# A change to a kernel

A Trainium2 kernel in raw Bass. Each change is traced through the code before it is run; then its result is given, and at the end why.

## The inputs

From the reference program:

~~~python
D_MODEL = 1024
BATCH = 1
SEQ = 256
DEPTH = 1
HEAD_DIM = 64
DIL_GROUPS = ((128, 1), (512, 4), (2048, 16))
N_DIL_GROUPS = 3
DIL_HEADS = 4
MOBA_HEADS = 8
MOBA_BLOCK = 256
MOBA_TOPK = 3
MOBA_Q_CHUNK = 16
N_SELF_HEADS = N_DIL_GROUPS * DIL_HEADS + MOBA_HEADS
REL_BUCKETS = 32
REL_MAX_DIST = 2048
N_MEM = 256
CROSS_HEADS = 4
CROSS_HEAD_DIM = 128
PEER_HEADS = 8
PEER_N_KEYS = 128
PEER_N_EXPERTS = PEER_N_KEYS * PEER_N_KEYS
PEER_KEY_DIM = 256
PEER_TOPK = 16
PEER_TOKEN_CHUNK = 128
RMS_EPS = 1e-6
NEG_INF = -1e30
DIL_WIDTH = N_DIL_GROUPS * 3 * DIL_HEADS * HEAD_DIM
MOBA_WIDTH = 3 * MOBA_HEADS * HEAD_DIM
GATE_WIDTH = 2 * D_MODEL
IN_COLS = DIL_WIDTH + MOBA_WIDTH + GATE_WIDTH
kernel_name = 'hybrid_dilated_moba_peer_layer'
_drawn_inputs = setup_inputs
def setup_inputs(seed: int = 0) -> dict:
    key = jax.random.key(seed)
    ks = jax.random.split(key, 20)
    f32 = jnp.float32
    D = D_MODEL
    def nrm(k, shape, scale):
        return jax.random.normal(k, shape, f32) * scale
    def gain(k, shape):
        return 1.0 + 0.05 * jax.random.normal(k, shape, f32)
    wa = DIL_HEADS * HEAD_DIM
    wb = MOBA_HEADS * HEAD_DIM
    wc = CROSS_HEADS * CROSS_HEAD_DIM
    return {
        'x': nrm(ks[0], (BATCH, SEQ, D), 1.0),
        'mem': nrm(ks[1], (BATCH, N_MEM, D), 1.0),
        'rel_bias': nrm(ks[2], (REL_BUCKETS, N_SELF_HEADS), 0.5),
        'g_mix': gain(ks[3], (DEPTH, D)),
        'w_in': nrm(ks[4], (DEPTH, D, IN_COLS), D ** -0.5),
        'b_gate': nrm(ks[5], (DEPTH, GATE_WIDTH), 0.02),
        'w_branch_a': nrm(ks[6], (DEPTH, wa, D), wa ** -0.5),
        'w_branch_b': nrm(ks[7], (DEPTH, wb, D), wb ** -0.5),
        'w_out': nrm(ks[8], (DEPTH, D, D), D ** -0.5),
        'g_cross': gain(ks[9], (DEPTH, D)),
        'g_mem': gain(ks[10], (DEPTH, D)),
        'w_q_cross': nrm(ks[11], (DEPTH, D, wc), D ** -0.5),
        'w_kv_cross': nrm(ks[12], (DEPTH, D, 2 * wc), D ** -0.5),
        'w_o_cross': nrm(ks[13], (DEPTH, wc, D), wc ** -0.5),
        'g_ffn': gain(ks[14], (DEPTH, D)),
        'w_q_peer': nrm(ks[15], (DEPTH, D, PEER_HEADS * PEER_KEY_DIM), D ** -0.5),
        'peer_sub_keys': nrm(ks[16], (DEPTH, 2, PEER_N_KEYS, PEER_KEY_DIM // 2), (PEER_KEY_DIM // 2) ** -0.5),
        'peer_u': nrm(ks[17], (DEPTH, PEER_N_EXPERTS, D), D ** -0.5),
        'peer_v': nrm(ks[18], (DEPTH, PEER_N_EXPERTS, D), 0.5),
        'g_final': gain(ks[19], (D,)),
    }
def setup_inputs(seed=0):
    import zlib
    import numpy as np
    out = dict(_drawn_inputs(seed))
    spreads = {}
    factors = {'b_gate': 5.849, 'g_cross': 2.932}
    for name, (base, spread) in spreads.items():
        noise = np.random.default_rng([zlib.crc32(name.encode()), seed]).standard_normal(out[name].shape)
        drawn = base * np.exp(spread * noise) if base else spread * noise
        out[name] = jnp.asarray(drawn.astype(out[name].dtype))
    for name, factor in factors.items():
        out[name] = (out[name] * factor).astype(out[name].dtype)
    return out
~~~

## The kernel

This version passes the check below. Parts that the changes do not touch are left out, as marked.

~~~python
from contextlib import ExitStack
import numpy as np
import concourse.bass as bass
from concourse import mybir
ALU = mybir.AluOpType
ACT = mybir.ActivationFunctionType
AX = mybir.AxisListType
F32 = mybir.dt.float32
F32R = mybir.dt.float32r
U32 = mybir.dt.uint32
BF16 = mybir.dt.bfloat16
P = 128
D = 1024
S = 256
TILES = S // P
CHUNKS = D // P
# ... lines 17 to 21 left out
CROSS_HEADS, CROSS_DIM = 4, 128
PEER_HEADS, PEER_KEYS, TOPK = 8, 128, 16
# ... lines 24 to 33 left out
PAIRS = sum(n * w for _, n, w in PAIR_ROWS)
# ... lines 35 to 38 left out
GATE_ORDER = [0, 1, 2, 5, 6, 7, 3, 4]
PANELS = ([f"qkv{j}" for j in range(15)] + [f"gate{j}" for j in GATE_ORDER]
# ... lines 41 to 43 left out
RAW_RING = 2
SPLIT_RING = 3
RING = 8
GROUP = 2
DIAGS = 4
UNITS = TILES * PEER_HEADS
# ... lines 50 to 55 left out
QUERIES_FIRST = 3
BLOCKS = 20
GATHERED_KEYS = PEER_KEYS - BLOCKS
GATHERED = GATHERED_KEYS * PEER_KEYS
CHUNK = 16
LISTED = 2 * CHUNK
# ... lines 62 to 97 stand in the diff
DOWN_BEHIND = {}
# ... lines 99 to 107 stand in the diff
QUERY_SLOTS = QUERY_UNITS * TOPK
BANKS = 4
# ... lines 110 to 113 left out
LOADED_EARLY = {"qkv2": None, "qpeer0": None, "qpeer2": None, "qpeer5": 6, "qpeer6": 7, "qpeer7": 1}
EARLY_BEHIND = {"out1": "qpeer0", "kv0": "qpeer5", "kv1": "qpeer6", "kv2": "qpeer2", "qpeer4": "qpeer7"}
# ... lines 116 to 123 stand in the diff
    for n in range(SLOTS):
# ... lines 125 to 131 stand in the diff
    return buffers, before
BUFFER_OF_SLOT, SLOT_BEFORE = ring_order()
LAST_GIVEN = max(n for n, b in enumerate(BUFFER_OF_SLOT) if b in GIVEN_BACK)
PLACE_OF = {"ocross1": OWN_PLACE, "qpeer0": PANELS.index("qcross0") % SPLIT_RING,
            "qpeer1": PANELS.index("qcross1") % SPLIT_RING}
LAST_PLACE = PANELS.index("ocross0") % SPLIT_RING
PANEL_BEFORE = {"qpeer0": "qcross0", "qpeer1": "qcross1", "qpeer2": "ocross0"}
def split_place(n):
    if PANELS[n] in PLACE_OF:
# ... lines 141 to 146 left out
    before = PANEL_BEFORE.get(name, PANELS[n - SPLIT_RING if n < LAST_SPLIT else n - 1])
# ... lines 148 to 159 left out
def product_order():
    order = []
    def add(name, engine):
        order.append((name, engine))
# ... lines 164 to 228 left out
    for kind in ("qpeer", "qturn", "key_score"):
        for h in range(2):
# ... lines 231 to 240 stand in the diff
        if i in UP_BEHIND and UP_BEHIND[i] % 2:
            add(f"up{UP_BEHIND[i] // 2}", "act")
        if i in LISTS_BEHIND:
            add(f"lists{LISTS_BEHIND[i]}", "dve")
# ... lines 245 to 247 left out
PRODUCTS = product_order()
PLACE = {name: n for n, (name, _) in enumerate(PRODUCTS)}
# ... lines 250 to 253 left out
    before = [other for other, _ in PRODUCTS[:PLACE[name]] if BANK_OF[other] == BANK_OF[name]]
# ... lines 255 to 258 left out
    return sum(1 for other, _ in PRODUCTS[:PLACE[name] + 1] if TAKER[other] == TAKER[name])
def high_count(name):
    return sum(1 for _, e in PRODUCTS[:PLACE[name] + 1] if e == "both")
# ... lines 262 to 265 left out
def build(nc, x_in, mem_in, rel_bias, panels, keys_in, experts, up_in, gain_cols, gain_rows, ident_in,
          onehot_in, mask_in, iota_in, count_in, out):
    with ExitStack() as ctx:
        def sb(name, shape, dt=F32):
            return ctx.enter_context(nc.sbuf_tensor(name, shape, dt))
        def sem(name):
            return ctx.enter_context(nc.semaphore(name))
# ... lines 273 to 275 left out
        with (nc.sbuf_tensor("w_hi", [P, SPLIT_RING, PANEL], F32R) as w_hi,
              nc.sbuf_tensor("w_lo", [P, SPLIT_RING, PANEL], F32R) as w_lo,
              nc.sbuf_tensor("o_hi", [P, CHUNKS, S], F32R) as o_hi,
              nc.sbuf_tensor("o_lo", [P, CHUNKS, S], F32R) as o_lo):
            pass
        late_ring = sb("late_ring", [P, 2 * SPLIT_RING + 2, 2 * D])
        with (nc.sbuf_tensor("h_hi", [P, CHUNKS, S], F32R) as h_hi,
              nc.sbuf_tensor("h_lo", [P, CHUNKS, S], F32R) as h_lo):
            pass
        with nc.sbuf_tensor("rowsT", [P, CHUNKS, S], F32) as rowsT:
# ... lines 286 to 300 left out
        with nc.sbuf_tensor("qpT", [P, 2, 2, S], F32) as qpT:
# ... lines 302 to 318 left out
        root = sb("root", [P, 5, TILES])
        rstd = sb("rstd", [P, 5, TILES])
# ... lines 321 to 327 stand in the diff
        pairs = sb("pairs", [P, 2, PAIRS])
        pairs_rest = sb("pairs_rest", [P, PAIRS])
        top = sb("top", [P, TOPK])
        top_at = sb("top_at", [P, TOPK], U32)
        top_atf = sb("top_atf", [P, TOPK])
        expert_f = sb("expert_f", [P, TOPK])
        expert = sb("expert", [P, 2, TOPK], U32)
        neg_top = sb("neg_top", [P, 1])
# ... lines 336 to 344 left out
        with (nc.sbuf_tensor("arena_below", [P, 5120], F32),
              nc.sbuf_tensor("own_hi", [P, PANEL], F32R) as own_hi,
              nc.sbuf_tensor("own_lo", [P, PANEL], F32R) as own_lo):
            pass
        arena = sb("arena", [P, 22528])
# ... lines 350 to 376 left out
        pick = work[:].rearrange("p (k c) -> p k c", k=TOPK)
        ring = part(0, RING, 2 * D)
        scores = arena[:, 16384:16384 + TILES * PEER_HEADS * 2 * PEER_KEYS]
# ... lines 380 to 400 left out
        by_lists = scores.rearrange("p (u c) -> p u c", u=UNITS)
        def expert_lists(first, last):
            return by_lists[:, 1, first * TOPK:last * TOPK]
        def gate_lists(first, last):
            return by_lists[:, 0, first * TOPK:last * TOPK]
        def expert_rows(u):
# ... lines 407 to 412 stand in the diff
            return qpT[:, h % 2, :, (1 - t) * P:(2 - t) * P]
        def split_parts(n):
            place = split_place(n)
            return (own_hi[:], own_lo[:]) if place == OWN_PLACE else (w_hi[:, place, :], w_lo[:, place, :])
        def raw_panel(n):
            name = PANELS[n]
            if name not in LOADED_EARLY:
                return raw[:, RAW_LOADED.index(name) % RAW_RING, :]
            if name in OVER_ARENA:
                return part(OVER_ARENA[name], PANEL)
            return at_buffer(LOADED_EARLY[name])
# ... lines 424 to 430 left out
        panel_in = [sem(f"panel_in{i}") for i in range(RAW_RING)]
        early_in = {name: sem(f"early_in_{name}") for name in LOADED_EARLY}
        w_hi_ready = sem("w_hi_ready")
        w_lo_ready = sem("w_lo_ready")
# ... lines 435 to 439 left out
        product_ready = sem("product_ready")
# ... lines 441 to 471 left out
        route_step = sem("route_step")
        top_ready = sem("top_ready")
# ... lines 474 to 477 left out
        experts_ready = sem("experts_ready")
# ... lines 479 to 484 left out
        acts_ready = sem("acts_ready")
# ... lines 486 to 491 stand in the diff
        list_step = sem("list_step")
# ... lines 493 to 498 left out
        last_rows_step = sem("last_rows_step")
# ... lines 500 to 515 left out
        FFN = 4
# ... lines 517 to 530 left out
        block = ctx.enter_context(nc.Block())
        @block.sync
        def _(sp):
# ... lines 534 to 552 left out
            for n, name in enumerate(PANELS):
# ... lines 554 to 557 left out
                if name == MEM_AFTER:
                    sp.dma_start(mem_rows, mem_in.rearrange("b (t p) d -> p (b t) d", p=P)).then_inc(mem_loaded, 16)
                if name in EARLY_BEHIND:
                    early = EARLY_BEHIND[name]
                    last_use = "cross_o1_1" if early == "qpeer7" else f"probs_t{SELF_HEADS - 1}"
                    sp.wait_ge(product_ready, PLACE[last_use] + 1)
                    sp.dma_start(raw_panel(PANELS.index(early)), panels[PANELS.index(early)]
                                 ).then_inc(early_in[early], 16)
                if name == LINE_AFTER:
                    sp.wait_ge(taken["dve"], taken_count("line"))
                    sp.dma_start(line_dram.ap().rearrange("q h c -> h q c"),
                                 line[0:SELF_HEADS].unsqueeze(1).to_broadcast([SELF_HEADS, LINE_COPIES, LINE_PAD])
                                 ).then_inc(line_out, 16)
# ... lines 571 to 577 stand in the diff
            sp.wait_ge(taken["act"], taken_count(f"key_score{PEER_HEADS - 1}"))
            sp.dma_start(count_row[:], count_in.to_broadcast([P, PEER_KEYS])).then_inc(count_in_place, 16)
            for j in range(2 * BLOCKS):
                i = j % len(tables)
                before = j - len(tables)
                if 0 <= before < BLOCKS and before % 2:
                    sp.wait_ge(product_ready, PLACE[f"up{before // 2}"] + 1)
                elif before >= 0:
                    sp.wait_ge(table_used, before // 2 + 1 if before < BLOCKS else before - BLOCKS // 2 + 1)
                first = GATHERED + (j - BLOCKS) * P
                table = up_in[j] if j < BLOCKS else experts[first:first + P, D:2 * D]
                sp.dma_start(tables[i], table).then_inc(table_in[i], 16)
            for n, (t, half) in enumerate(((0, 0), (0, 1), (1, 1))):
                sp.wait_ge(final_ready, n + 1)
                cols = slice(half * 512, (half + 1) * 512)
                sp.dma_start(out[0, t * P:(t + 1) * P, cols], x[:, t, cols]).then_inc(out_done, 16)
            sp.wait_ge(out_done, 16 * 2 * TILES)
        @block.tensor
        def _(pe):
            def begin(name):
                before = product_before(name)
                if before:
                    pe.wait_ge(taken[TAKER[before]], taken_count(before))
                return bank(name)
# ... lines 602 to 611 left out
            def turn(stage, xn):
                pe.wait_ge(xn_ready, NORM[stage] + 1)
                for c in range(4):
# ... lines 615 to 619 left out
                    mm.then_inc(product_ready, 1)
            def channels_by_tokens(name, acts_t):
                w = panel(name)
                b = begin(name)
                for blk in range(2):
                    for k in range(CHUNKS):
# ... lines 626 to 631 stand in the diff
                b = begin(name)
                for t in range(TILES):
                    for k in range(CHUNKS):
                        mm = split_product(b[:, t * S:(t + 1) * S],
                                           cut(acts_t, slice(None), k, slice(t * P, (t + 1) * P)),
                                           cut(w, slice(None), slice(k * S, (k + 1) * S)), k == 0, k == CHUNKS - 1)
                mm.then_inc(product_ready, 1)
            def all_taken(name):
                for e in ("act", "dve"):
                    count = sum(1 for other, _ in PRODUCTS[:PLACE[name] + 1] if TAKER[other] == e)
                    if count:
                        pe.wait_ge(taken[e], count)
            h_pair = (h_hi, h_lo)
# ... lines 645 to 655 left out
            def first_product():
                high, low = split_parts(0)
                b = begin("qkv0")
                def add(weights, moving, k, first=False, last=False):
                    for blk in range(2):
                        at = k * S + blk * P
                        mm = pe.matmul(b[:, blk * S:(blk + 1) * S], weights[:, at:at + P], moving[:, k, :],
                                       start=first and blk == 0, stop=last, skip_group_check=True)
                    return mm
# ... lines 665 to 874 left out
            def use_group(t, i):
                pe.wait_ge(diag_ready, i + 1)
                for n in range(i * GROUP, (i + 1) * GROUP):
                    row = slot(n)
                    for half in range(2):
                        at = D + half * 512
# ... lines 881 to 884 left out
            def key_score(h):
# ... lines 886 to 933 left out
            def row_turn(t):
                pe.wait_ge(h_rows_ready, t + 1)
                for half in range(2):
# ... lines 937 to 940 left out
                    mm.then_inc(product_ready, 1)
            def table(j):
                pe.wait_ge(table_in[j % len(tables)], 16 * (j // len(tables) + 1))
# ... lines 944 to 951 stand in the diff
                    mm = pe.matmul(b[:, block % 2 * S:(block % 2 + 1) * S], up[:, k * P:(k + 1) * P], rowsT[:, k, :],
                                   start=(k == 0), stop=(k == CHUNKS - 1))
                mm.then_inc(product_ready if block % 2 else table_used, 1)
            def turn_lists(t):
                b = begin(f"lists{t}")
                pe.wait_ge(gate_step, 3 * PEER_HEADS * (t + 1))
                units = (t * PEER_HEADS, (t + 1) * PEER_HEADS)
                pe.transpose(b[:, 0:P], expert_lists(*units), ident[:])
                pe.transpose(b[:, P:2 * P], gate_lists(*units), ident[:]).then_inc(product_ready, 1)
# ... lines 961 to 982 left out
            for i in range(last_unit):
# ... lines 984 to 997 left out
                    query_turn(2, i // 5)
# ... lines 999 to 1005 stand in the diff
                    row_turn(TURN_BEHIND[i])
                if i in UP_BEHIND:
                    up_product(UP_BEHIND[i])
                if i in LISTS_BEHIND:
                    turn_lists(LISTS_BEHIND[i])
# ... lines 1011 to 1020 left out
            for s in range(SINGLES_FROM, TOPK):
# ... lines 1022 to 1025 left out
                for half in range(2):
                    at = D + half * 512
# ... lines 1028 to 1033 left out
        def _(act):
# ... lines 1035 to 1042 left out
            def split_panel(n):
                if PANELS[n] in LOADED_EARLY:
                    act.wait_ge(early_in[PANELS[n]], 16)
                else:
                    i = RAW_LOADED.index(PANELS[n])
                    act.wait_ge(panel_in[i % RAW_RING], 16 * (i // RAW_RING + 1))
                if n >= SPLIT_RING:
                    act.wait_ge(product_ready, PLACE[place_free_behind(n)] + 1)
                nc.scalar.copy(split_parts(n)[0], raw_panel(n)).then_inc(w_hi_ready, 1)
                split[0] += 1
                if PANELS[n] in BIAS_BEHIND:
                    load_bias(BIAS_BEHIND.index(PANELS[n]))
# ... lines 1055 to 1060 left out
            def took(instruction):
                instruction.then_inc(taken["act"], 1)
# ... lines 1063 to 1077 left out
            def turned(stage, dst, gain, first=0):
                for c in range(first, 4):
                    b = take(f"turn_{stage}{c}")
                    for k in range(2):
                        i = nc.scalar.activation(dst[:, 2 * c + k, :], b[:, k * S:(k + 1) * S], ACT.Copy,
                                                 scale=gains[:, gain + 2 * c + k:gain + 2 * c + k + 1])
# ... lines 1084 to 1104 left out
            def take_gate(j):
                pace(f"gate{j}")
                b = take(f"gate{j}")
                for k in range(2):
                    at = 2 * j + k
# ... lines 1110 to 1159 left out
            def take_queries(j):
                b = take(f"qcross{j}")
                took(nc.scalar.activation(qcT[:, 2 * j:2 * j + 2, :].rearrange("p a b -> p (a b)"), b, ACT.Copy,
                                          scale=-(CROSS_DIM ** -0.5)))
# ... lines 1164 to 1209 left out
            def scale_rows(t):
                act.wait_ge(product_ready, PLACE[f"turn{t}_1"] + 1)
                act.wait_ge(ffn_rstd_ready, t + 1)
                nc.scalar.activation(h_rows[:, t, :], h_rows[:, t, :], ACT.Copy, scale=rstd[:, FFN, t:t + 1]
                                     ).then_inc(h_rows_ready, 1)
# ... lines 1215 to 1221 left out
            def expert_softmax(n):
                act.wait_ge(top_ready, n)
                nc.scalar.activation(top_exp[:], top[:], ACT.Exp, bias=neg_top[:, 0:1],
                                     accum_out=top_sum[:, 0:1]).then_inc(top_exp_ready, 1)
            def weigh(u, g):
# ... lines 1227 to 1232 left out
                for s in range(g * GROUP, (g + 1) * GROUP):
                    i = nc.scalar.activation(acts[:, s:s + 1], acts[:, s:s + 1], ACT.Copy,
                                             scale=gathered_gates(u)[:, s:s + 1])
                i.then_inc(weights_ready, 1)
                act.wait_ge(weights_ready, u * (TOPK // GROUP) + (g + 1))
                if u or g * GROUP >= DIAGS - GROUP:
                    act.wait_ge(slot_free, u * TOPK + (GROUP * (g + 1) - DIAGS))
# ... lines 1240 to 1242 left out
            by_unit = scores.rearrange("p (t h k) -> p t h k", t=TILES, h=PEER_HEADS)
# ... lines 1244 to 1250 left out
            def take_scores_tile(h, t):
                b = take(f"key_score{h}_{t}")
                act.wait_ge(ffn_rstd_ready, t + 1)
                took(nc.scalar.activation(by_unit[:, t, h, :], b[:, 0:S], ACT.Copy, scale=rstd[:, FFN, t:t + 1]))
            def take_query(h):
                b = take(f"qpeer{h}")
# ... lines 1257 to 1266 stand in the diff
            take_scores_tile(0, 0)
            late_o_high(0)
            late_o_high(1)
            scale_rows(0)
            split_panel(PANELS.index("qpeer2"))
# ... lines 1272 to 1283 left out
            def take_crossed(t):
                act.wait_ge(slot_free, (PEER_HEADS if t == 0 else UNITS - 1) * TOPK)
                if t:
                    act.wait_ge(crossed_summed, t)
                nc.scalar.copy(crossed, ps[:, 0:2, :].rearrange("p a b -> p (a b)")).then_inc(crossed_out, 1)
            def take_row_turn(t):
                for half in range(2):
# ... lines 1291 to 1296 stand in the diff
                                          ACT.Gelu))
            for i in range((UNITS - 1) * TOPK // GROUP):
# ... lines 1299 to 1304 stand in the diff
                if i == 1:
# ... lines 1306 to 1318 stand in the diff
                    take_scores(QUERY_BEHIND[i - 3])
                if i in TAKE_TURN_BEHIND:
                    take_row_turn(TAKE_TURN_BEHIND[i])
# ... lines 1322 to 1359 left out
        def _(dve):
# ... lines 1361 to 1363 left out
            def took(instruction):
                instruction.then_inc(taken["dve"], 1)
            split = [0]
            def split_panel(n):
                dve.wait_ge(w_hi_ready, n + 1)
                high, low = split_parts(n)
                nc.vector.tensor_tensor(low, raw_panel(n), high.bitcast(F32), ALU.subtract).then_inc(w_lo_ready, 1)
                split[0] += 1
# ... lines 1372 to 1545 left out
            def rows_rstd(t):
                dve.wait_ge(ffn_root_ready, t + 1)
                nc.vector.reciprocal(rstd[:, FFN, t:t + 1], root[:, FFN, t:t + 1]).then_inc(ffn_rstd_ready, 1)
# ... lines 1549 to 1553 left out
            gained_half(0, 1)
            turned_half(0, 1)
# ... lines 1556 to 1598 stand in the diff
                        first = ranked[:, :, 0, row:row + rows].unsqueeze(3).to_broadcast([P, 2, rows, width])
                        second = ranked[:, :, 1, 0:width].unsqueeze(2).to_broadcast([P, 2, rows, width])
                        i = nc.vector.tensor_tensor(o, first, second, ALU.add)
# ... lines 1602 to 1638 stand in the diff
            def pair_sums(rows_of, at):
                for row, rows, col, width in rows_of:
                    o = pairs[:, :, at:at + rows * width].rearrange("p a (r w) -> p a r w", w=width)
                    first = ranked[:, :, 0, row:row + rows].unsqueeze(3).to_broadcast([P, 2, rows, width])
                    second = ranked[:, :, 1, col:col + width].unsqueeze(2).to_broadcast([P, 2, rows, width])
# ... lines 1644 to 1684 left out
            def route_others():
# ... lines 1686 to 1707 left out
                nc.vector.max_index(top_at[:, rest], top[:, rest], pairs_rest[:]).then_inc(top_ready, 1)
                dve.wait_ge(top_ready, 1)
                nc.vector.tensor_copy(top_atf[:, rest], top_at[:, rest]).then_inc(rest_step, 1)
# ... lines 1711 to 1715 left out
                nc.vector.tensor_reduce(expert_f[:, rest], pick[:, rest], AX.X, ALU.add).then_inc(rest_step, 1)
                dve.wait_ge(rest_step, 11)
                nc.vector.tensor_copy(expert[:, 0, rest], expert_f[:, rest]).then_inc(experts_ready, 1)
            def gate_weights(u):
                if u == 1:
                    nc.vector.tensor_copy(expert_lists(0, 1), expert_f[:])
                dve.wait_ge(top_exp_ready, u + 1)
                nc.vector.reciprocal(top_inv[:], top_sum[:]).then_inc(gate_step, 1)
                dve.wait_ge(gate_step, u * 3 + 1)
                nc.vector.tensor_scalar(gate_lists(u, u + 1), top_exp[:], top_inv[:, 0:1], None, ALU.mult
                                        ).then_inc(gate_step, 1)
                dve.wait_ge(gate_step, u * 3 + 2)
                nc.vector.scalar_tensor_tensor(gathered_gates(u), expert_lists(u, u + 1) if u else expert_f[:],
                                               float(GATHERED), gate_lists(u, u + 1), ALU.is_lt, ALU.mult
                                               ).then_inc(gate_step, 1)
# ... lines 1731 to 1737 stand in the diff
                    else:
                        dve.wait_ge(first_dots, n // GROUP)
                dve.wait_ge(slot_in[buffer_of(n)], landed_count(n))
                row = slot(n)[:, 0:D]
                i = nc.vector.tensor_tensor_reduce(row if n < len(FIRST_BUFFERS) else products[s % GROUP], row,
# ... lines 1743 to 1760 left out
            def take_lists(t):
# ... lines 1762 to 1764 left out
                done = 6 * t
# ... lines 1766 to 1815 left out
            def last_weight_diag(s):
                dve.wait_ge(last_act, s - SINGLES_FROM + 1)
                dve.wait_ge(slot_free, (UNITS - 1) * TOPK + s - DIAGS + 1)
# ... lines 1819 to 1823 left out
            split_panel(PANELS.index("qpeer2"))
            turned_rows(1)
            rows_mean(1)
            rows_rstd(1)
            gate_weights(0)
            dve.wait_ge(h_rows_ready, 1)
            def list_last_rows():
                for half in range(2):
                    nc.vector.tensor_scalar(last_rows_f[:, half, :], expert_lists(UNITS - 1, UNITS)[:, TOPK - HALVED:], 2.0,
                                            float(half), ALU.mult, ALU.add).then_inc(last_rows_step, 1)
                dve.wait_ge(last_rows_step, 2)
                nc.vector.tensor_copy(last_rows[:].rearrange("p a b -> p (a b)"),
                                      last_rows_f[:].rearrange("p a b -> p (a b)")).then_inc(last_rows_ready, 1)
            for n in range((UNITS - 1) * TOPK):
                if n == PEER_HEADS * TOPK:
                    dve.wait_ge(h_rows_ready, 2)
# ... lines 1840 to 1847 stand in the diff
                    take_lists(LISTS_AT[n])
                if n == COUNT_AT:
# ... lines 1850 to 1857 left out
            def finish(t):
# ... lines 1859 to 1863 left out
                nc.vector.reciprocal(rstd[:, n, t:t + 1], root[:, n, t:t + 1]).then_inc(rstd_ready, 1)
# ... lines 1865 to 1889 left out
        def _(pool):
# ... lines 1891 to 1930 left out
            for n in range(SLOTS - HALVED):
# ... lines 1932 to 1935 left out
                elif s == (TOPK // 2 if u == 0 else 0):
                    pool.wait_ge(experts_ready, u + 1)
                if n == OWN_PLACE_OVER:
                    pool.wait_ge(product_ready, PLACE["ocross1_1"] + 1)
                if n == FIRST_BUFFERS.index(10):
                    pool.wait_ge(product_ready, PLACE["qpeer0_1"] + 1)
# ... lines 1942 to 1949 stand in the diff
            def issue_half(i, half, landed):
                nc.gpsimd.indirect_dma_start(
# ... lines 1952 to 1993 left out
    for at in range(LINE):
# ... lines 1995 to 2004 left out
    return np.eye(P, dtype=np.float32), onehot, mask, iota, np.arange(PEER_KEYS, dtype=np.float32)[None]
# ... lines 2006 to 2039 left out
~~~

## The check

Each version is built for the chip and then run in the instruction-level simulator with its race detector on. The run must end, and the outputs must be finite and agree with the reference within bounds. A version can fail by a data race, a semaphore race, a deadlock, NaN or inf, wrong values, a read of memory that it has not written, or a refusal by the build. The simulator fills memory that was never written with NaN and refuses most reads of bytes that still belong to an earlier tile.

## Change 1, to the kernel above

~~~diff
--- before.py
+++ after.py
@@ -62,36 +62,46 @@
 TOKEN_CHUNKS = S // CHUNK
 PIECES = 3
 TO_WHOLE = 1.5 * 2 ** 23
+ROUTE_STEPS = 15
+WAITING_STEPS = (2, 3, 4, 7, 8, 9, 10, 13, 14)
+RANK_STEPS_EARLY, RANK_STEPS_LATE = 9, 8
+PICK_STEPS_EARLY, PICK_STEPS_LATE = 4, 3
 def over_slots(unit, first, last):
     n = last - first + 1
-    return {first + i: [(unit, k) for k in range(16 * i // n, 16 * (i + 1) // n)] for i in range(n)}
+    return {first + i: [(unit, k + 1) for k in range(ROUTE_STEPS * i // n, ROUTE_STEPS * (i + 1) // n)]
+            for i in range(n)}
 EARLY_ROUTED = 6
 LATE_ROUTE, ROUTE_SLOTS = 80, 9
+LATE_STEPS = {1: 0, 2: 1, 3: 2, 4: 3, 6: 6, 7: 7, 8: 7, 9: 8, 10: 8, 12: 11, 13: 12, 14: 13}
 ROUTE_AT = {}
-for part_of_route in (over_slots(1, 0, 10), over_slots(2, 11, 21), over_slots(3, 26, 37), over_slots(4, 38, 50),
-                      over_slots(5, 51, 65), over_slots(6, 66, 79)):
+for part_of_route in (over_slots(1, 0, 10), over_slots(2, 11, 21), over_slots(3, 29, 39), over_slots(4, 40, 51),
+                      over_slots(5, 52, 65), over_slots(6, 66, 79)):
     ROUTE_AT.update(part_of_route)
-GATES_AT = {13: 1, 25: 2, 42: 3, 56: 4, 70: 5, 82: 6}
-SOFTMAX_BEHIND = {3: 2, 8: 3, 17: 4, 23: 5, 31: 6, 38: 7}
+GATES_AT = {13: 1, 25: 2, 43: 3, 56: 4, 70: 5, 82: 6}
+SOFTMAX_BEHIND = {3: 2, 8: 3, 18: 4, 24: 5, 31: 6, 38: 7}
+RANKS_BEHIND, TOP_BEHIND, ROWS_BEHIND = {}, {}, {}
 for unit in range(EARLY_ROUTED + 1, UNITS):
     begun = LATE_ROUTE + ROUTE_SLOTS * (unit - EARLY_ROUTED - 1)
-    ROUTE_AT.update(over_slots(unit, begun, begun + ROUTE_SLOTS - 1))
-    SOFTMAX_BEHIND[(begun + 6) // GROUP] = unit + 1
-    GATES_AT[begun + ROUTE_SLOTS + 2] = unit
-LAST_ROWS_AT = LATE_ROUTE + ROUTE_SLOTS * (UNITS - EARLY_ROUTED - 1) + 1
-TURN_BEHIND = {40: 0, 41: 1}
-TAKE_TURN_BEHIND = {41: 0, 42: 1}
-UP_FROM = 44
+    for step, at in LATE_STEPS.items():
+        ROUTE_AT.setdefault(begun + at, []).append((unit, step))
+    RANKS_BEHIND[(begun + 3) // GROUP] = unit
+    TOP_BEHIND[(begun + 8) // GROUP] = unit
+    ROWS_BEHIND[(begun + 13) // GROUP] = unit
+    GATES_AT[begun + 11] = unit
+LAST_ROWS_AT = LATE_ROUTE + ROUTE_SLOTS * (UNITS - EARLY_ROUTED - 1) + 6
+TURN_BEHIND = {7: 0, 9: 1}
+TAKE_TURN_BEHIND = {8: 0, 10: 1}
+UP_FROM = 37
 UP_BEHIND = {UP_FROM + b: b for b in range(BLOCKS)}
 TAKE_UP_BEHIND = {UP_FROM + 2 * j + 2: j for j in range(BLOCKS // 2)}
-LISTS_BEHIND = {51: 0, 84: 1}
-LISTS_AT = {106: 0, 171: 1}
-COUNT_AT = 112
+LISTS_BEHIND = {48: 0, 83: 1}
+LISTS_AT = {100: 0, 170: 1}
+COUNT_AT = 84
 ONEHOT_AT = {}
 GATHER_GATES_BEHIND = {}
 WEIGHTS_AT = {}
 for q in range(TOKEN_CHUNKS):
-    begun = 128 + 4 * q if q < TOKEN_CHUNKS // 2 else 172 + 3 * (q - TOKEN_CHUNKS // 2)
+    begun = 114 + 6 * q if q < TOKEN_CHUNKS // 2 else 172 + 3 * (q - TOKEN_CHUNKS // 2)
     ONEHOT_AT[begun] = q
     GATHER_GATES_BEHIND[(begun + 2) // GROUP] = q
     WEIGHTS_AT[begun + 6] = q
@@ -99,9 +109,7 @@
 for b in range(BLOCKS):
     DOWN_BEHIND.setdefault(100 + b * 19 // BLOCKS, []).append(b)
 PLAIN_GROUPS = (PEER_HEADS * TOPK // GROUP,)
-SPLIT_LO_AT = {15: 3, 27: 4, 39: 5, 52: 6, 66: 7}
-SPLIT_HI_BEHIND = {4: 3, 11: 4, 17: 5, 23: 6, 30: 7}
-QUERY_BEHIND = {8: 3, 14: 4, 20: 5, 27: 6, 34: 7}
+QUERY_BEHIND = {11: 3, 16: 4, 21: 5, 26: 6, 33: 7}
 LAST_SPLIT = PANELS.index("qpeer2")
 OWN_PLACE = SPLIT_RING
 QUERY_UNITS = PEER_HEADS - QUERIES_FIRST
@@ -116,8 +124,8 @@
 RAW_LOADED = [name for name in PANELS if name not in LOADED_EARLY]
 FIRST_BUFFERS = [0, 5, 8, 2, 3, 4, 9, 10, 11, 12]
 PRODUCT_BUFFER = 13
-JOINS = {52: 6, 68: 7, 78: 1}
-GIVEN_BACK, GIVEN_FROM = (10, 11, 12), 70
+JOINS = {20: 14, 22: 15, 46: 6, 60: 7, 74: 1}
+GIVEN_BACK, GIVEN_FROM = (10, 11, 12, 14, 15), 62
 def ring_order():
     waiting, user = list(FIRST_BUFFERS), {}
     buffers, before = [], []
@@ -125,7 +133,8 @@
         if n == GIVEN_FROM:
             waiting = [b for b in waiting if b not in GIVEN_BACK]
         b = JOINS[n] if n in JOINS else waiting.pop(0)
-        waiting.append(b)
+        if n < GIVEN_FROM or b not in GIVEN_BACK:
+            waiting.append(b)
         buffers.append(b)
         before.append(user.get(b))
         user[b] = n
@@ -231,10 +240,11 @@
             add(f"{kind}{h}_1", "act")
     query(2, 0)
     query(2, 1)
-    for h in range(QUERIES_FIRST, PEER_HEADS):
-        add(f"qpeer{h}", "act")
-        add(f"key_score{h}", "act")
     for i in range(GROUPS):
+        if i in QUERY_BEHIND:
+            add(f"qpeer{QUERY_BEHIND[i]}", "act")
+        if i - 2 in QUERY_BEHIND:
+            add(f"key_score{QUERY_BEHIND[i - 2]}", "act")
         if i in TURN_BEHIND:
             for half in range(2):
                 add(f"row_turn{TURN_BEHIND[i]}_{half}", "act")
@@ -321,7 +331,6 @@
         spare = sb("spare", [P, 1])
         half_sq = sb("half_sq", [P, 3])
         ffn_sq = sb("ffn_sq", [P, 2 * TILES])
-        key_cur = sb("key_cur", [P, 2, PEER_KEYS])
         key_rest = sb("key_rest", [P, 2, PEER_KEYS])
         ranked = sb("ranked", [P, 2, 2, TOPK])
         ranked_i = sb("ranked_i", [P, 2, TOPK], U32)
@@ -407,6 +416,12 @@
             return expert[:, u, :] if u < 2 else by_lists[:, u, 0:TOPK].bitcast(U32)
         def gathered_gates(u):
             return gate[:, u, :] if u < 2 else by_lists[:, u, TOPK:2 * TOPK]
+        def ranked_count(u):
+            return 4 + (RANK_STEPS_EARLY * (u - 1) if u <= EARLY_ROUTED else
+                        RANK_STEPS_EARLY * EARLY_ROUTED + RANK_STEPS_LATE * (u - EARLY_ROUTED - 1))
+        def picked_count(u):
+            return (PICK_STEPS_EARLY * u if u <= EARLY_ROUTED else
+                    PICK_STEPS_EARLY * EARLY_ROUTED + PICK_STEPS_LATE * (u - EARLY_ROUTED))
         def landed_count(n):
             return 16 * BUFFER_OF_SLOT[:n + 1].count(BUFFER_OF_SLOT[n])
         def query_rows(h, t):
@@ -486,6 +501,10 @@
         diag_ready = sem("diag_ready")
         final_ready = sem("final_ready")
         first_dots = sem("first_dots")
+        pick_step = sem("pick_step")
+        ranks_cast = sem("ranks_cast")
+        top_cast = sem("top_cast")
+        top_negated = sem("top_negated")
         table_in = [sem(f"table_in{i}") for i in range(len(tables))]
         table_used = sem("table_used")
         count_in_place = sem("count_in_place")
@@ -571,7 +590,7 @@
                 if name == "qpeer1":
                     sp.wait_ge(w_lo_ready, PANELS.index("qpeer0") + 1)
                     sp.dma_start(g_ffn_row, gain_rows[0:1].to_broadcast([P, D])).then_inc(rows_in, 16)
-            sp.wait_ge(w_lo_ready, PANELS.index("qpeer4") + 1)
+            sp.wait_ge(product_ready, PLACE["qpeer4"] + 1)
             sp.dma_start(g_final_row, gain_rows[1:2].to_broadcast([P, D])).then_inc(final_row_in, 16)
             sp.wait_ge(slot_free, LAST_GIVEN + 1)
             sp.wait_ge(ffn_sq_ready, 2 * TILES)
@@ -626,6 +645,22 @@
                         at = k * S + blk * P
                         mm = split_product(b[:, blk * S:(blk + 1) * S], cut(w, slice(None), slice(at, at + P)),
                                            cut(acts_t, slice(None), k, slice(None)), k == 0, k == CHUNKS - 1)
+                mm.then_inc(product_ready, 1)
+            def whole_query(h):
+                name = f"qpeer{h}"
+                if name in LOADED_EARLY:
+                    pe.wait_ge(early_in[name], 16)
+                else:
+                    i = RAW_LOADED.index(name)
+                    pe.wait_ge(panel_in[i % RAW_RING], 16 * (i // RAW_RING + 1))
+                w = raw_panel(PANELS.index(name))
+                b = begin(name)
+                all_taken("row_turn1_1")
+                for blk in range(2):
+                    for k in range(CHUNKS):
+                        at = k * S + blk * P
+                        mm = pe.matmul(b[:, blk * S:(blk + 1) * S], w[:, at:at + P], rowsT[:, k, :],
+                                       start=(k == 0), stop=(k == CHUNKS - 1))
                 mm.then_inc(product_ready, 1)
             def tokens_by_channels(name, acts_t):
                 w = panel(name)
@@ -944,8 +979,6 @@
                 return tables[j % len(tables)]
             def up_product(block):
                 name = f"up{block // 2}"
-                if block == 0:
-                    all_taken("row_turn1_1")
                 b = bank(name) if block % 2 else begin(name)
                 up = table(block)
                 for k in range(CHUNKS):
@@ -999,7 +1032,7 @@
                 if i in (1, 6):
                     query_scores(2, i // 6)
                 if i in QUERY_BEHIND:
-                    channels_by_tokens(f"qpeer{QUERY_BEHIND[i]}", h_pair)
+                    whole_query(QUERY_BEHIND[i])
                 if i - 2 in QUERY_BEHIND:
                     key_score(QUERY_BEHIND[i - 2])
                 if i in TURN_BEHIND:
@@ -1257,10 +1290,7 @@
                 took(nc.scalar.copy(qpT[:, h % 2, :, :].rearrange("p a b -> p (a b)"), b))
             def take_scores(h):
                 b = take(f"key_score{h}")
-                for t in range(TILES):
-                    i = nc.scalar.activation(by_unit[:, t, h, :], b[:, t * S:(t + 1) * S], ACT.Copy,
-                                             scale=rstd[:, FFN, t:t + 1])
-                took(i)
+                took(nc.scalar.copy(by_unit[:, :, h, :], b.rearrange("p (t k) -> p t k", t=TILES)))
             take_query_tile(0, 0)
             take_turned_query(0, 0)
             take_cross_turn(1, 1)
@@ -1291,6 +1321,18 @@
                     b = take(f"row_turn{t}_{half}")
                     took(nc.scalar.copy(rowsT[:, 4 * half:4 * half + 4, t * P:(t + 1) * P],
                                         b.rearrange("p (k c) -> p k c", k=4)))
+            def cast_ranks(u):
+                act.wait_ge(route_step, ranked_count(u))
+                nc.scalar.activation(ranked[:, 1, 0, :], ranked_i[:, 0, :], ACT.Copy, scale=float(PEER_KEYS))
+                nc.scalar.copy(ranked[:, 1, 1, :], ranked_i[:, 1, :]).then_inc(ranks_cast, 1)
+            def cast_top(u):
+                act.wait_ge(top_ready, u + 1)
+                nc.scalar.copy(top_atf[:], top_at[:]).then_inc(top_cast, 1)
+                nc.scalar.activation(neg_top[:], top[:, 0:1], ACT.Copy, scale=-1.0).then_inc(top_negated, 1)
+                act.wait_ge(top_negated, u - EARLY_ROUTED)
+            def cast_rows(u):
+                act.wait_ge(pick_step, picked_count(u))
+                nc.scalar.copy(expert_rows(u), expert_lists(u, u + 1)).then_inc(experts_ready, 1)
             def take_up(j):
                 b = take(f"up{j}")
                 took(nc.scalar.activation(in_block_acts[:, 2 * j:2 * j + 2, :].rearrange("p a b -> p (a b)"), b,
@@ -1299,6 +1341,13 @@
                 weigh(i // (TOPK // GROUP), i % (TOPK // GROUP))
                 if i in SOFTMAX_BEHIND:
                     expert_softmax(SOFTMAX_BEHIND[i])
+                if i in ROWS_BEHIND:
+                    cast_rows(ROWS_BEHIND[i])
+                if i in RANKS_BEHIND:
+                    cast_ranks(RANKS_BEHIND[i])
+                if i in TOP_BEHIND:
+                    cast_top(TOP_BEHIND[i])
+                    expert_softmax(TOP_BEHIND[i] + 1)
                 if i == 0:
                     take_query_tile(2, 0)
                     take_turned_query(2, 0)
@@ -1306,13 +1355,11 @@
                     take_scores_tile(2, 0)
                 if i == 4:
                     take_query_tile(2, 1)
-                if i in SPLIT_HI_BEHIND:
-                    split_panel(PANELS.index(f"qpeer{SPLIT_HI_BEHIND[i]}"))
                 if i == 5:
                     take_turned_query(2, 1)
-                if i == 7:
+                    scale_rows(1)
+                if i == 6:
                     take_scores_tile(2, 1)
-                    scale_rows(1)
                 if i - 2 in QUERY_BEHIND:
                     take_query(QUERY_BEHIND[i - 2])
                 if i - 3 in QUERY_BEHIND:
@@ -1556,43 +1603,44 @@
             split_panel(PANELS.index("qpeer1"))
             rows_mean(0)
             rows_rstd(0)
-            STEPS = 14
-            def after_step(u, k):
-                dve.wait_ge(route_step, u * STEPS + (k - STEPS))
+            def rank_step(u, done):
+                dve.wait_ge(route_step, ranked_count(u) - 4 + done)
+            def choice_step(u, left):
+                dve.wait_ge(pick_step, picked_count(u) - left)
             def route_step_of(u, k):
-                if k == 0:
+                late = u > EARLY_ROUTED
+                keys = by_lists[:, u, :].rearrange("p (a k) -> p a k", a=2)
+                if k == 1:
                     if u < PEER_HEADS:
                         dve.wait_ge(taken["act"], taken_count(f"key_score{u}_0" if u < QUERIES_FIRST
                                                               else f"key_score{u}"))
-                    nc.vector.tensor_copy(key_cur[:].rearrange("p a b -> p (a b)"),
-                                          scores[:, u * 2 * PEER_KEYS:(u + 1) * 2 * PEER_KEYS]
-                                          ).then_inc(route_step, 1)
-                elif k == 1:
-                    after_step(u, 1)
-                    nc.vector.max(ranked[:, 0, 0, 0:8], key_cur[:, 0, :])
-                    nc.vector.max(ranked[:, 0, 1, 0:8], key_cur[:, 1, :]).then_inc(route_step, 1)
+                    nc.vector.max(ranked[:, 0, 0, 0:8], keys[:, 0, :])
+                    nc.vector.max(ranked[:, 0, 1, 0:8], keys[:, 1, :]).then_inc(route_step, 1)
                 elif k == 2:
-                    after_step(u, 2)
-                    nc.vector.match_replace(key_rest[:, 0, :], ranked[:, 0, 0, 0:8], key_cur[:, 0, :], -3e38)
-                    nc.vector.match_replace(key_rest[:, 1, :], ranked[:, 0, 1, 0:8], key_cur[:, 1, :], -3e38
+                    rank_step(u, 1)
+                    nc.vector.match_replace(key_rest[:, 0, :], ranked[:, 0, 0, 0:8], keys[:, 0, :], -3e38)
+                    nc.vector.match_replace(key_rest[:, 1, :], ranked[:, 0, 1, 0:8], keys[:, 1, :], -3e38
                                             ).then_inc(route_step, 1)
                 elif k == 3:
-                    after_step(u, 3)
+                    rank_step(u, 2)
                     nc.vector.max(ranked[:, 0, 0, 8:16], key_rest[:, 0, :])
                     nc.vector.max(ranked[:, 0, 1, 8:16], key_rest[:, 1, :]).then_inc(route_step, 1)
                 elif k == 4:
-                    after_step(u, 4)
-                    nc.vector.max_index(ranked_i[:, 0, 0:8], ranked[:, 0, 0, 0:8], key_cur[:, 0, :])
-                    nc.vector.max_index(ranked_i[:, 1, 0:8], ranked[:, 0, 1, 0:8], key_cur[:, 1, :])
+                    rank_step(u, 3)
+                    nc.vector.max_index(ranked_i[:, 0, 0:8], ranked[:, 0, 0, 0:8], keys[:, 0, :])
+                    nc.vector.max_index(ranked_i[:, 1, 0:8], ranked[:, 0, 1, 0:8], keys[:, 1, :])
                     nc.vector.max_index(ranked_i[:, 0, 8:16], ranked[:, 0, 0, 8:16], key_rest[:, 0, :])
                     nc.vector.max_index(ranked_i[:, 1, 8:16], ranked[:, 0, 1, 8:16], key_rest[:, 1, :]
                                         ).then_inc(route_step, 1)
                 elif k == 5:
-                    after_step(u, 5)
+                    rank_step(u, 4)
                     nc.vector.tensor_scalar(ranked[:, 1, 0, :], ranked_i[:, 0, :], float(PEER_KEYS), None, ALU.mult)
                     nc.vector.tensor_copy(ranked[:, 1, 1, :], ranked_i[:, 1, :]).then_inc(route_step, 1)
                 elif k == 6:
-                    after_step(u, 6)
+                    if late:
+                        dve.wait_ge(ranks_cast, u - EARLY_ROUTED)
+                    else:
+                        rank_step(u, 5)
                     at = 0
                     for row, rows, width in PAIR_ROWS:
                         o = pairs[:, :, at:at + rows * width].rearrange("p a (r w) -> p a r w", w=width)
@@ -1602,37 +1650,42 @@
                         at += rows * width
                     i.then_inc(route_step, 1)
                 elif k == 7:
-                    after_step(u, 7)
+                    rank_step(u, 5 if late else 6)
                     nc.vector.max(top[:, 0:8], pairs[:, 0, :]).then_inc(route_step, 1)
                 elif k == 8:
-                    after_step(u, 8)
+                    rank_step(u, 6 if late else 7)
                     nc.vector.match_replace(pairs_rest[:], top[:, 0:8], pairs[:, 0, :], -3e38).then_inc(route_step, 1)
                 elif k == 9:
-                    after_step(u, 9)
-                    nc.vector.max(top[:, 8:16], pairs_rest[:])
-                    nc.vector.tensor_scalar(neg_top[:], top[:, 0:1], -1.0, None, ALU.mult).then_inc(route_step, 1)
+                    rank_step(u, 7 if late else 8)
+                    i = nc.vector.max(top[:, 8:16], pairs_rest[:])
+                    if not late:
+                        i = nc.vector.tensor_scalar(neg_top[:], top[:, 0:1], -1.0, None, ALU.mult)
+                    i.then_inc(route_step, 1)
                 elif k == 10:
-                    after_step(u, 10)
+                    rank_step(u, 8 if late else 9)
                     nc.vector.max_index(top_at[:, 0:8], top[:, 0:8], pairs[:, 0, :])
                     nc.vector.max_index(top_at[:, 8:16], top[:, 8:16], pairs_rest[:]).then_inc(top_ready, 1)
                 elif k == 11:
                     dve.wait_ge(top_ready, u + 1)
-                    nc.vector.tensor_copy(top_atf[:], top_at[:]).then_inc(route_step, 1)
+                    nc.vector.tensor_copy(top_atf[:], top_at[:]).then_inc(pick_step, 1)
                 elif k == 12:
-                    after_step(u, 11)
+                    if late:
+                        dve.wait_ge(top_cast, u - EARLY_ROUTED)
+                    else:
+                        choice_step(u, 3)
                     nc.vector.tensor_tensor(pick[:], top_atf[:].unsqueeze(2).to_broadcast([P, TOPK, PAIRS]),
                                             iota[:].unsqueeze(1).to_broadcast([P, TOPK, PAIRS]), ALU.is_equal
-                                            ).then_inc(route_step, 1)
+                                            ).then_inc(pick_step, 1)
                 elif k == 13:
-                    after_step(u, 12)
+                    choice_step(u, 2)
                     nc.vector.tensor_tensor(pick[:], pick[:],
                                             pairs[:, 1, :].unsqueeze(1).to_broadcast([P, TOPK, PAIRS]), ALU.mult
-                                            ).then_inc(route_step, 1)
+                                            ).then_inc(pick_step, 1)
                 elif k == 14:
-                    after_step(u, 13)
-                    nc.vector.tensor_reduce(expert_lists(u, u + 1), pick[:], AX.X, ALU.add).then_inc(route_step, 1)
+                    choice_step(u, 1)
+                    nc.vector.tensor_reduce(expert_lists(u, u + 1), pick[:], AX.X, ALU.add).then_inc(pick_step, 1)
                 elif k == 15:
-                    after_step(u, 14)
+                    choice_step(u, 0)
                     nc.vector.tensor_copy(expert_rows(u), expert_lists(u, u + 1)).then_inc(experts_ready, 1)
             now = scores[:, 0:2 * PEER_KEYS].rearrange("p (a k) -> p a k", a=2)
             best, rest = slice(0, TOPK // 2), slice(TOPK // 2, TOPK)
@@ -1731,7 +1784,7 @@
             def dot(n):
                 u, s = n // TOPK, n % TOPK
                 single_before = n - 2 >= (UNITS - 1) * TOPK + SINGLES_FROM
-                stepped = any(k > 0 for _, k in ROUTE_AT.get(n - 1, ()))
+                stepped = any(k in WAITING_STEPS for _, k in ROUTE_AT.get(n - 1, ()))
                 if n >= len(FIRST_BUFFERS) + 2 and not stepped and not single_before:
                     if s % GROUP:
                         dve.wait_ge(dots_ready, n // GROUP)
@@ -1840,8 +1893,6 @@
                 dot(n)
                 if n in GATES_AT:
                     gate_weights(GATES_AT[n])
-                if n in SPLIT_LO_AT:
-                    split_panel(PANELS.index(f"qpeer{SPLIT_LO_AT[n]}"))
                 for u, k in ROUTE_AT.get(n, ()):
                     route_step_of(u, k)
                 if n in LISTS_AT:
@@ -1942,8 +1993,8 @@
                 if n == FIRST_BUFFERS.index(12):
                     pool.wait_ge(product_ready, PLACE["qpeer1_1"] + 1)
                 if n in JOINS:
-                    early = [name for name in LOADED_EARLY if LOADED_EARLY[name] == JOINS[n]][0]
-                    pool.wait_ge(w_lo_ready, PANELS.index(early) + 1)
+                    over = [name for name in LOADED_EARLY if LOADED_EARLY[name] == JOINS[n]]
+                    pool.wait_ge(product_ready, PLACE[over[0] if over else "qpeer2_1"] + 1)
                 if SLOT_BEFORE[n] is not None:
                     wait_apart(pool, slot_free, SLOT_BEFORE[n] + 1)
                 issue(n)
~~~

### Trace

1. Hunks in order.
- Constants: `over_slots` spreads steps 1..15. Late units get `LATE_STEPS`, `RANKS_BEHIND`, `TOP_BEHIND`, `ROWS_BEHIND`. Gates, softmaxes, turns, up products, lists and count are re-timed.
- `SPLIT_LO_AT`/`SPLIT_HI_BEHIND` go; `QUERY_BEHIND` moves.
- Ring: `JOINS` gains buffers 14 and 15 at 20 and 22, given back from 62.
- `product_order`: queries interleaved by group.
- `key_cur` removed; `ranked_count`, `picked_count` and four semaphores added.
- sp: the `g_final_row` load waits for product `qpeer4`.
- PE: `whole_query` multiplies a raw panel by `rowsT`.
- ACT: `take_scores` loses its scale; `cast_ranks`, `cast_top`, `cast_rows` added; `scale_rows(1)` moves to group 5.
- DVE: routing reads `by_lists` directly; `pick_step` is split from `route_step`; `stepped` uses `WAITING_STEPS`.
- Pool: join waits become product waits.

2. Do the counts agree? An early unit increments `route_step` in steps 1 to 9, nine times; a late one in 1,2,3,4,6,7,8,9, eight times. `ranked_count(7)` = 4+54 = 58 is the value after step 4 of unit 7. `rank_step(u, 5 if late else 6)` then asks 54+5 = 59, met by step 6. `picked_count(6)` = 24 and `picked_count(7)` = 27, matching four and three increments. `top_ready` is 1 from unit 0 and u+1 from unit u. The counts close.

3. Do queries arrive before their routes? Unit 3: PE at groups 11 and 13, ACT takes scores at 14 (slots 28, 29), and routing starts at slot 29 after `dot(29)`. Group 14 needs only dots 28 and 29, so no cycle. Unit 4: ACT 19 against slot 40; unit 5: 24 against 52; unit 6: 29 against 66; unit 7: 36 against 80. `PRODUCTS` places each query ahead of the same group's row turn, as PE does.

4. Who writes `rowsT` before `whole_query`? Row turns are at PE groups 7 and 9, taken by ACT at 8 and 10; the first query at 11 holds `all_taken("row_turn1_1")`. `scale_rows(1)` at ACT group 5 increments `h_rows_ready`, which `row_turn(1)` awaits. The scale dropped from `take_scores` is already in `h_rows`. The operands are F32 in SBUF with at most S = 256 columns, within one bank per block. This closes.

5. Joins. Slot 46 waits for `qpeer5` (PE group 21, slots 42 and 43); slot 60 for `qpeer6` (group 26); slot 74 for `qpeer7` (group 33). Slots 20 and 22 wait for `qpeer2_1`. Each is an earlier PE product needing only earlier slots, so no cycle appears. The aliasing of buffers 14 and 15 rests partly on lines left out.

6. Early softmaxes. Unit 1 step 10 is at slot 7, group 3. Unit 3 over 29..39 has step 10 at slot 36, softmax at group 18 (36, 37), gate at 43. Unit 4: slot 47, group 24, gate 56. Unit 5: slot 61, group 31, gate 70. Unit 6: slot 75, group 38, gate 82. Each gate comes after its unit's step 14, which is at 39, 51, 65 and 79 or earlier.

7. Late units. For unit 7, `begun` = 80. The dictionary is read as `for step, at in LATE_STEPS.items()`, so steps 1..4 fall at 80..83, step 6 at 86, 7 and 8 at 87, 9 and 10 at 88, 12 at 91, 13 at 92, 14 at 93. `cast_ranks(7)` is behind group 41, after step 4 at 83. `cast_top(7)` is behind 44, after step 10 at 88. `cast_rows(7)` is behind 46, after step 14 at 93. All can proceed, and DVE at 86 and 91 waits for groups already fed.

8. Do overlapping units collide? Unit 8 runs 89, 90, 91, 92, then step 6 at 95. It rewrites `ranked_i` at 92, after unit 7's step 6 waited for `ranks_cast`. It rewrites `pairs` at 95, after the step 13 read at 92. `top` is rewritten at 96, after gate 7 waited for `top_exp_ready`. ACT rewrites `top_atf` for unit 8 behind `top_ready` 9, incremented at 97, after step 12 of unit 7. Those close.

9. Does gate 7 have its inputs? `GATES_AT[begun + 11] = unit` puts `gate_weights(7)` at slot 91, and the loop runs gates before route steps. It computes `gathered_gates(u)` from `expert_lists(u, u + 1) if u else expert_f[:]`, `float(GATHERED)`, `gate_lists(u, u + 1)` with `ALU.is_lt, ALU.mult`. The writer of `expert_lists(7, 8)` is step 14, `nc.vector.tensor_reduce(expert_lists(u, u + 1), ...)`, at slot 93. The old schedule finished routing at 88, before the gate at 91. Now the gate is two slots ahead of its list.

10. What is read at slot 91? `by_lists[:, 1, 112:128]`, which is unit 1's first-half key scores for keys 112..127, written by the score copies and never replaced. They are finite and of order one. GATHERED = 108*128 = 13824, so `is_lt` is true in every lane and no gate is zeroed.

11. The consequence: experts at or above 13824, 20/128 of the index range, keep a nonzero gate in the gathered path, while the block path (up products, lists, one-hots) serves them too. The later correct list at 93 feeds `cast_rows` and the transposed lists, but nothing printed recomputes `gathered_gates`. If the gather brings such rows they count twice; if it skips them, the gate weights whatever the buffer holds. Every late unit, 7 to 15, is affected: unit 15 gates at 163 and lists at 165. No DVE scheduling freedom can reverse this, since gate and list sit in one in-order queue.

12. Is it a race instead? The gate reads before the write on one engine. Step 14 waits by `choice_step(u, 1)` for step 13, issued after the gate. The old data was ordered long before, so finding 9 is a value error.

13. Remaining: `turn_lists(1)` waits for `gate_step` 48, met at slot 163, yet reads `expert_lists(8, 16)`, written for unit 15 at 165. At PE group 83, a preceding `use_group(83)` would chain through dots 166 and 167 and order it; after only `use_group(82)` the last dot is 165, ahead of step 14. The order of those calls is left out, so this is possible only. Lists 0 at group 48 is past slot 93 either way.

14. `list_last_rows` at slot 80+81+6 = 167 reads unit 15's list, two slots after step 14. `dot(167)` waits for `dots_ready` 83, which dot 165 meets before step 14. The Trainium skill's VectorE page says the DRAIN does not make a same-engine read-after-write safe. The call site with any wait of its own is left out, so this too stays possible.

15. `stepped`: each kept step waits on a DVE step issued after `dot(n-2)`: step 13 at 92 on 12 at 91, step 7 at 87 on 6 at 86, step 9 at 88 on 8 at 87. Steps 1, 6 and 12 are rightly excluded. `COUNT_AT` 84 follows the unit 7 key scores taken at group 36.

16. Ranking: the premature read of late units' expert lists is certain on every schedule and yields finite numbers, with about one in six of the selected experts misweighted in nine of sixteen units. A race around the last list (steps 13 and 14) is possible and second. The forecast is wrong values.

Verdict before the run: it gives wrong values (chance of passing: 5 in 100).

### Result

The version failed with a data race.

~~~text
RaceCondition: Single-core race (core 0)
READ(arena) without proper synchronization with prior op WRITE(arena) which is DVE instruction #1110, but this READ is only synchronized with DVE instructions through #1109.
Prior Instruction I-8645 : DVE TensorReduce wait:S[pick_step]>=50 out=[dt.float32@arena_set+16880:[[22528, 128], [1, 16]]] in=[dt.float32@work_set:[[800, 128], [50, 16], [1, 50]]] op=AluOpType.add axis=AxisListType.X  update:S[pick_step]++1
Current Instruction I-8651 : DVE TensorScalarPtr out=[dt.float32@last_rows_f_set:[[4, 128], [1, 2]]] in=[dt.float32@arena_set+16894:[[22528, 128], [1, 2]], 2, 0] op0=AluOpType.mult reverse0=False op1=AluOpType.add reverse1=False apply_transpose=False is_tensor_scalar_addr=False is_scalar_tensor_tensor=False is_tensor_tensor_scan=False negate_second_output=False  update:S[last_rows_step]++1
~~~

## Trying a fix

Step 14 found the reported race: DVE #1110, unit 15's `tensor_reduce`, is unawaited when `list_last_rows` reads at +16894, so that read needs `pick_step` 51. Step 9's gate, two slots before its list, is the same slip, and `GATES_AT` must follow offset 13.

~~~diff
--- before.py
+++ after.py
@@ -88,5 +88,5 @@
     TOP_BEHIND[(begun + 8) // GROUP] = unit
     ROWS_BEHIND[(begun + 13) // GROUP] = unit
-    GATES_AT[begun + 11] = unit
+    GATES_AT[begun + 14] = unit
 LAST_ROWS_AT = LATE_ROUTE + ROUTE_SLOTS * (UNITS - EARLY_ROUTED - 1) + 6
 TURN_BEHIND = {7: 0, 9: 1}
@@ -1882,4 +1882,5 @@
             dve.wait_ge(h_rows_ready, 1)
             def list_last_rows():
+                dve.wait_ge(pick_step, picked_count(UNITS - 1))
                 for half in range(2):
                     nc.vector.tensor_scalar(last_rows_f[:, half, :], expert_lists(UNITS - 1, UNITS)[:, TOPK - HALVED:], 2.0,
~~~

The wait asks for 24 + 27 = 51, reached at slot 165 and never passed. Gates 7 to 15 now run at slots 94 to 166, after their lists and before the next unit rewrites `top` at offset 16. `turn_lists(0)` at group 48 still follows gate 7, and `gate_step` 48 now covers unit 15's list. The chief remaining risk is a second fault in left-out lines, such as the aliasing of buffers 14 and 15. Chance of passing: 80 in 100.

The patched version passed the check.

The run confirms that the patched version, not run on a chip, meets the whole check. The added wait cures the reported race, and the later gate makes `gathered_gates` read finished lists. The two hunks were not tested apart; gate 15's own waits on `gate_step` now also stand between the reduce and slot 167, so the wait on 51 may be spare there. The late gates run three slots later; the ACT casts stay.

## Why change 1 failed

The rule that decides the case is the one behind the message: a DVE read needs a wait that covers the earlier DVE write of the same bytes, or an explicit drain between the two, and queue order alone is not accepted. Before the change, step 15 ran on DVE for units 1 to 15, and its `after_step(u, 14)` gave that wait. `LATE_STEPS` omits step 15, and `cast_rows` waits on ACT instead.

The Trainium skill's VectorE page agrees that a same-engine read after write needs a semaphore. That page also measured that one intervening DVE op removed the stale read, and dots 166 and 167 intervene, so harm on a chip from this pair is unclear (not run).

The trace in hindsight. Step 14 found the exact pair, with slots 165 and 167 and `dots_ready` 83 falling short, but called it only "possible" because the call site was left out. The removed protection was printed: late units lose the DVE wait of the old step 15.

Step 16 then ranked the early gate first because it is certain. It did not weigh that values are compared after the run, while the detector stops during it.

Step 9's fault is real in the code, though the run stopped before its values were compared. It is not the same slip as the race, as the fix called it: the gate was issued before the reduce, so it needed a later slot, and a wait there for the reduce could never have been met. The patched version lacks it, with the gate at `begun + 14`.

Step 13's doubt is also gone there: gate 15 runs at slot 166, behind the reduce in the DVE queue, so `gate_step` 48 now comes after unit 15's list and `turn_lists(1)` is ordered behind it.

To carry over. When a step that carried a wait moves to another engine, look on the old engine for later readers of the same bytes that relied on that wait. Rank a race met during the run ahead of wrong values compared at its end.
